# A change to a kernel

A Trainium2 kernel in raw Bass. Each change is traced through the code before it is run; then its result is given, and at the end why.

## The inputs

From the reference program:

~~~python
D_MODEL = 1024
BATCH = 1
SEQ = 512
DEPTH = 2
HEAD_DIM = 64
N_A_LAYERS = DEPTH // 2
N_B_LAYERS = DEPTH - N_A_LAYERS
MAIN_W = (3 * D_MODEL) // 4
DIFF_HEADS = MAIN_W // (2 * HEAD_DIM)
DIFF_W = DIFF_HEADS * 2 * HEAD_DIM
SB_HEADS = MAIN_W // HEAD_DIM
SB_W = SB_HEADS * HEAD_DIM
MEM_HEADS = 4
MEM_LEN = 256
MEM_W = D_MODEL - MAIN_W
MEM_HEAD_DIM = MEM_W // MEM_HEADS
MIX_W = DIFF_W + MEM_W
A_IN = 3 * DIFF_W + MEM_W + MIX_W
B_IN = SB_W + MEM_W + MIX_W
ROPE_DIM = HEAD_DIM // 4
ROPE_THETA = 500000.0
BLOCK = 128
EPS = 1e-6
CHUNK = 64
GM_WIDTH = 1024
GM_GROUPS = 4
GM_BLOCK = 128
MLA_HEADS = 8
MLA_NOPE = 128
MLA_ROPE = 64
MLA_VDIM = 128
MLA_QK_DIM = MLA_NOPE + MLA_ROPE
MLA_Q_RANK = 384
MLA_KV_RANK = 256
MLA_WIDTH = MLA_HEADS * MLA_VDIM
ROPE_THETA_2 = 10000.0
Q_BLOCK = 128
LRU_WIDTH = 1280
LRU_BLOCKS = 16
LRU_BW = LRU_WIDTH // LRU_BLOCKS
LRU_C = 8.0
CONV_W = 4
N_IN = sum(IN_SIZES)
_drawn_inputs = setup_inputs
def setup_inputs(seed=0):
    out = dict(first_inputs(seed))
    for name, value in second_inputs(seed + 1).items():
        if name != "x":
            out[name + "_2"] = value
    return out
def setup_inputs(seed=0):
    import zlib
    import numpy as np
    out = dict(_drawn_inputs(seed))
    spreads = {}
    factors = {'a_q_norm': 4.754,
     'a_k_norm': 4.111,
     'a_lambda_q1': 3.3,
     'a_lambda_k2': 8.0,
     'a_subln': 3.773,
     'kv_norm': 5.679,
     'b_norm': 5.498,
     'mem_norm': 8.0,
     'mem_q_norm': 8.0,
     'mem_k_norm': 8.0,
     'gm_ln_g_2': 40.288,
     'gm_ln_b_2': 42.424,
     'gm_bs_2': 36.8,
     'mla_q_norm_g_2': 23.371,
     'mla_kv_norm_g_2': 22.996,
     'lru_b_a_2': 64.0,
     'lru_b_x_2': 64.0,
     'post_norm_g_2': 23.032,
     'lru_conv_w_2': 4.9,
     'lru_conv_b_2': 8.0,
     'lru_w_a_2': 8.0,
     'lru_w_x_2': 8.0,
     'lru_lambda_2': 8.0,
     'w_proj_c_2': 4.444}
    for name, (base, spread) in spreads.items():
        noise = np.random.default_rng([zlib.crc32(name.encode()), seed]).standard_normal(out[name].shape)
        drawn = base * np.exp(spread * noise) if base else spread * noise
        out[name] = __import__('jax').numpy.asarray(drawn.astype(out[name].dtype))
    for name, factor in factors.items():
        out[name] = (out[name] * factor).astype(out[name].dtype)
    return out
~~~

## The kernel

This version passes the check below. Parts that the changes do not touch are left out, as marked.

~~~python
import math
import numpy as np
import concourse.bass as bass
from concourse import mybir
FP32 = mybir.dt.float32
FP32R = mybir.dt.float32r
INT32 = mybir.dt.int32
BF16 = mybir.dt.bfloat16
ACT = mybir.ActivationFunctionType
ALU = mybir.AluOpType
AX_X = mybir.AxisListType.X
P = 128
SEQ, DM = 512, 1024
KT = DM // P
TB = SEQ // P
HD = 64
# ... lines 17 to 22 left out
LAYERS = 2
LH = 8
QR, KVR = 3, 2
# ... lines 26 to 28 left out
EPS = 1e-6
# ... lines 30 to 32 left out
RAWS, RING = 2, 5
# ... lines 34 to 44 left out
def names(prefix, n):
    return [f"{prefix}{i}" for i in range(n)]
# ... lines 47 to 72 left out
def beside_latent():
    gate = lambda t: [(2, None)] * 3 + [(2, ("zb", t))]
# ... lines 75 to 106 left out
    def mark(self, kind, *keys):
        sem = self.sem(kind)
        self.counts[kind] += 1
        for key in keys:
            self.plan[key, self.section] = (kind, self.counts[kind])
        return sem, 1
    def after(self, *key):
        if not self.rehearsed:
            return self.sem("rehearsal"), 1
        kind, count = self.rehearsed[key, self.section]
        return self.sem(kind), count
# ... lines 118 to 124 left out
        return key if key[0] in self.COUNTED else (self.part, *key)
    def mark(self, kind, *keys):
        return self.signals.mark(kind, *[self.named(k) for k in keys])
    def after(self, *key):
        return self.signals.after(*self.named(key))
def build(nc, stream, x_in, mem_in, pos_in, const_in, tables_in, first_in, layer_in, rows_in, ws_in, out, plans):
    base = -(-nc.sbuf_base // 64) * 64
    cursor = [0]
    def place(name, at, shape, dt=FP32):
        size = int(np.prod(shape[1:]))
        assert base + 4 * (at + size) <= nc.sbuf_usable_end, name
        return nc.alloc_sbuf_tensor_at(name, shape, dt, offset=base + 4 * at)
# ... lines 137 to 151 left out
    sq = sb("sq", [P, 2, SEQ])
    std = sb("std", [P, 2, SEQ])
    at_var = cursor[0]
    half_var = sb("half_var", [P, SEQ])
    tmp = sb("tmp", [P, SEQ])
    small = sb("small", [P, 64])
# ... lines 158 to 161 left out
    raw = sb("raw", [P, 2, SEQ])
    nrm = sb("nrm", [P, 2, SEQ])
    rot = sb("rot", [P, 2, SEQ])
    gate = sb("gate", [P, 2, SEQ])
    at_y = cursor[0]
# ... lines 167 to 186 left out
    kr, v2 = place("kr", at_y + 5120, [P, SEQ]), place("v2", at_y + 5632, [P, TB, DM])
    merged = place("merged", at_0, [P, KT, SEQ])
    gv = place("gv", at_0 + 4608, [P, TB, DM])
    ws, bs = place("ws", at_0 + 8704, [P, 4, P]), place("bs", at_0 + 9216, [P, 4 * P])
    rows = place("rows", at_y + 8 * 2 * SEQ, [P, 2, DM])
    xpad, state = place("xpad", at_raw, [P, 2, 1024]), place("state", at_0 + 4608, [P, LT, SEQ])
# ... lines 193 to 198 stand in the diff
    proj = [bank("proj0"), bank("proj1")]
    stat, turned = bank("stat"), bank("turned")
    score = [bank("score0"), bank("score1")]
    ptp, mix = bank("ptp"), bank("mix")
    apart = (score + proj, [ptp, turned])
    beside = (score + [turned, proj[1]], [ptp, ptp])
    def c(name, n=P):
        return const[:, CONST_COLS[name]:CONST_COLS[name] + n]
# ... lines 207 to 210 left out
    def lc(l, name, i=0):
        return lcols[:, l, LAYER_COLS[name] + i:LAYER_COLS[name] + i + 1]
# ... lines 213 to 215 left out
    landed = [nc.alloc_semaphore(f"slot_landed{p}") for p in range(RING)]
# ... lines 217 to 222 left out
    cols_loaded = nc.alloc_semaphore("cols_loaded")
# ... lines 224 to 226 left out
    first = Part(signals, "first")
    layers = [Part(signals, l) for l in range(LAYERS)]
# ... lines 229 to 265 left out
    def run(kinds, ahead, now, after, begin=None, at=0):
# ... lines 267 to 288 left out
    def b_gate(t):
        return yf2[:, t, :] if t < 6 else qk[0][t - 6][:, :]
# ... lines 291 to 322 left out
    def gate_done(kind, z):
        if kind == "mla":
            return BESIDE_LATENT[z][1]
        done = gate_units(kind, z) // 8
# ... lines 327 to 329 left out
            self.n = dict.fromkeys(("job", "sq", "norm", "turn", "head", "step", "map", "unit", "tile", "gate"), 0)
        def next(self, what):
            self.n[what] += 1
            return self.n[what] - 1
# ... lines 334 to 361 left out
    def pe_program(pe):
# ... lines 363 to 386 left out
        def mm(o, lhsT, rhs, start, stop):
            return nc.tensor.matmul(o, lhsT, rhs, start=start, stop=stop)
# ... lines 389 to 398 left out
        def job_units(S, C, W, pairs, cols=SEQ, at=None, n=0):
            j = C.next("job")
            at = (j % 2 if n < 2 else n) if at is None else at
            bank_ = proj[at] if at < 2 else lru_bank(j, n)
# ... lines 403 to 405 left out
            for i, (name, lhsT, rhs, key) in enumerate(pairs):
                W.need(name)
                if key is not None:
                    pe.wait_ge(*S.after(*key))
# ... lines 410 to 416 left out
        def job(S, C, W, pairs, cols=SEQ, n=0):
# ... lines 418 to 425 left out
        def full(S, C, W, name, src, key, cols=SEQ, release_=True):
            s = W.slot(name)
            job(S, C, W, [(name, s(k * P, k * P + P), both(src, k, 0, cols), key(k) if key else None)
                          for k in range(KT)], cols)
            if release_:
                W.finish(name)
        def tokens(S, C, W, slots, src, key, width, blocks, first_tile=0, reads=False, places=None):
            j0 = C.n["job"]
            per = SLOT // width
            for n, name in enumerate(slots):
                s = W.slot(name)
                W.need(name)
                for b in range(blocks):
                    if n == 0 and places:
                        pe.wait_ge(*S.after("read", last_at.get(places[b], j0 - 1)))
# ... lines 441 to 444 left out
                    for k in range(per):
                        tile = first_tile + n * per + k
                        if b == 0 and key:
                            pe.wait_ge(*S.after(*key(tile)))
# ... lines 449 to 451 left out
                            release(W, begun)
                    if n == len(slots) - 1:
                        ins.then_inc(*S.mark("projected", ("job", C.next("job"))))
                        plans["released", j0 + b] = W.gone
# ... lines 456 to 462 stand in the diff
                return mm(token_bank(j0 + b, b)[:, :], W.slot(slots[b])(k * P, k * P + P)[w], src[:, k, v, :], start, stop)
            for b in ahead:
                W.need(slots[b])
                if b == 0:
                    pe.wait_ge(*S.after(*(("h_upper", *key(0)[1:-1]) if key(0)[0] == "h" else key(0))))
                hold(S, j0 + b, b)
                begun = term(b, 0, 0, 0, True)
                term(b, 0, 1, 0)
                if b == 0:
                    release(W, begun)
            pe.wait_ge(*S.after(*key(0)))
# ... lines 474 to 479 stand in the diff
                        continue
                    begun = term(b, k, 0, 0)
                    term(b, k, 0, 1)
                    ins = term(b, k, 1, 0, stop=k == KT - 1)
                    if k == KT - 1:
                        release(W, begun)
                        ins.then_inc(*S.mark("projected", ("job", C.next("job"))))
                        plans["released", j0 + b] = W.gone
                        W.finish(slots[b])
                for b in range(len(slots)):
                    if joins[b] != k:
                        continue
                    W.need(slots[b])
                    hold(S, j0 + b, b)
                    for q in range(k + 1):
                        for w, v in TERMS:
                            term(b, q, w, v, q == 0 and (w, v) == TERMS[0])
        def squares(S, C, weights, n, cols=SEQ, between=None):
            m = C.next("norm")
            if m:
                pe.wait_ge(*S.after("sums_used", m - 1))
            if between:
                between(0)
            for i in range(n):
                if between and i + 1 < n:
                    between(i + 1)
                t = C.next("sq")
# ... lines 507 to 521 stand in the diff
                    .then_inc(*S.mark("summed", ("sq_used", i), *([("sums", m)] if i == t else [])))
        def turn(S, C, swap, n):
            m = C.next("turn")
            pe.wait_ge(*S.after("nrm", n))
            if m:
                pe.wait_ge(*S.after("turned_used", m - 1))
            mm(turned[:, :], swap, nrm[:, n % 2, :], True, True).then_inc(*S.mark("turned", ("turned", m)))
        def heads(S, C, W, jobs, rotate, cols=SEQ, together=None, between=None):
# ... lines 530 to 560 left out
        def attention(S, C, parts, after=(), gates=None, begin=None, part=None):
# ... lines 562 to 590 left out
            def now(previous, kind, z, t, e, i):
                s = C.next("step")
                pe.wait_ge(*S.after("prob", s))
                at_bank, bank_ = copied_from(part, kind, z, s)
# ... lines 595 to 600 left out
                src = prob2[:, s % 4, :] if kind == "mla" else prob1[:, 2 * (s % 4) + (kind == "stick"), :]
# ... lines 602 to 639 left out
        S, C = first, Counts()
        W = Stream()
# ... lines 642 to 657 left out
        for l, s in enumerate("ab"):
            t_ = "a" if s == "a" else "kv"
            hkey = lambda k, t_=t_: ("h", t_, k)
# ... lines 661 to 667 left out
                nc.tensor.matmul(ptp[:, 0:2], c("ones")[0:HD, :], small[0:HD, 8:10], start=True, stop=True)\
# ... lines 669 to 671 left out
            else:
# ... lines 673 to 681 left out
                hkey = lambda k: ("h", "b", k)
                heads(S, C, W, [lambda n=n: full(S, C, W, n, h, hkey) for n in names("b.qm", 2)], 0,
                      between=lambda: full(S, C, W, "b.q0", h, hkey))
# ... lines 685 to 722 left out
                next(gates)
            def outs(d):
                if d == 0:
                    group(S, C, W, names(f"{s}.out", 4), y, lambda k: ("y", s, k))
                elif d >= 4:
# ... lines 728 to 755 stand in the diff
                    r, a = up_slot(b0 + k)
                    w = W.slot(f"up{r}")
                    pairs.append((f"up{r}", w(a * P, a * P + P), both(y, first_in_ + k, 0, SEQ), None))
                yield from job_units(S, C, W, pairs, at=at, n=place)
                if up_slot(b0 + n)[0] > r:
# ... lines 761 to 766 left out
            pe.wait_ge(*S.after("c", QR - 1))
# ... lines 768 to 778 left out
            def second_pair():
# ... lines 780 to 783 left out
                pe.wait_ge(*S.after("read", last_at[4]))
# ... lines 785 to 843 left out
            def lru_gates(half):
# ... lines 845 to 853 left out
                for g in range(2):
                    jobs = []
# ... lines 856 to 874 left out
                jobs = [opened(8), opened(9)]
                def across(pairs, start, stop):
                    for n, (g, k) in pairs:
                        w = block(12 + n)
                        for term, (u, v) in enumerate(TERMS):
                            for low in range(2):
                                rows_ = slice(HD * low, HD * low + HD)
                                j, bank_ = jobs[(g + low) % 2]
# ... lines 883 to 891 left out
                                elif (n, term) == (pairs[-1][0], 2):
                                    ins.then_inc(*S.mark("rows_summed", ("rows_summed", half)))
# ... lines 894 to 897 left out
                pe.wait_ge(*S.after("rows_summed", half))
# ... lines 899 to 908 left out
            for d in range(KT):
                pairs = []
                for k in range(LT):
                    n = LT * d + k
                    w = W.slot(f"c.proj{n // 8}")
                    pairs.append((f"c.proj{n // 8}", w(n % 8 * P, n % 8 * P + P), both(y, k, 0, SEQ),
                                  ("y", "c", k) if d == 0 else None))
                job(S, C, W, pairs)
# ... lines 917 to 925 stand in the diff
            for d in range(SUMMED):
                mm(sum_bank(d), c("ident"), x[:, d, :], True, False)
            for d in range(SUMMED):
                pe.wait_ge(*S.after("scaled", d))
                mm(sum_bank(d), c("ident"), mixed[:, d, :], False, True).then_inc(*S.mark("added_x", ("x_sum", d)))
    def act_program(act):
# ... lines 932 to 937 left out
        def feed(upto):
            for p in range(fed[0], min(upto, SLOTS)):
                act.wait_ge(*slot_arrival(p))
                if p >= RING:
                    act.wait_ge(slots_used, p + 1 - RING)
                nc.scalar.activation(upper[:, p % RING, :], slot_source(p), ACT.Copy).then_inc(split_upper, 1)
                fed[0] = p + 1
        wanted = [0]
        def next_job(S, C, later=False):
            j = C.next("job")
            wanted[0] = plans.get(("released", j + 1 if later == "gate" else j), 0) + RING
            if not later:
                feed(wanted[0])
# ... lines 951 to 957 stand in the diff
                plans["squares_at", tag] = C.n["sq"]
            for i, (src, key) in enumerate(srcs):
                if jobs and i + 1 < len(srcs):
                    between(i + 1)
                    next_job(S, C, i + 1 == len(srcs) - 1)
                t = C.next("sq")
                if t >= 2:
                    act.wait_ge(*S.after("sq_used", t - 2))
# ... lines 966 to 984 stand in the diff
                    act.wait_ge(*S.after("half_var_used", m - 1 - half))
                nc.scalar.activation(half_var[:, half * cols:half * cols + cols], stat[:, 0:cols], ACT.Identity,
                                     bias=small[:, 1:2], scale=-0.5 * scale).then_inc(*S.mark("rooted", ("sums_used", m)))
        def root_ended(S, C, cols=SEQ, square=None):
            m = C.n["norm"] - 1
            act.wait_ge(*S.after("ln_var", m))
            nc.scalar.activation(std[:, m % 2, 0:cols], std[:, m % 2, 0:cols], ACT.Exp, scale=-0.5)\
                .then_inc(*S.mark("rooted", ("std", m)))
            if square is not None:
                act.wait_ge(*S.after("std", m))
                nc.scalar.activation(square, std[:, m % 2, 0:cols], ACT.Square).then_inc(*S.mark("rooted", ("std_sq", m)))
        def heads(S, C, n, cols=SEQ, together=False, between=None):
            for i in range(n + 1):
                if i < n:
                    j, k, t = next_job(S, C), C.next("head"), C.next("sq")
                    bank_ = token_bank(j, i if together and i < 4 else 0)
# ... lines 1001 to 1003 left out
                    nc.scalar.activation(raw[:, k % 2, 0:cols], bank_[:, 0:cols], ACT.Copy)\
                        .then_inc(*S.mark("raw_copied", ("raw", k)))
                    if t >= 2:
                        act.wait_ge(*S.after("sq_used", t - 2))
                    nc.scalar.activation(sq[:, t % 2, 0:cols], bank_[:, 0:cols], ACT.Square)\
                        .then_inc(*S.mark("squared", ("sq", t), ("read", j)))
# ... lines 1010 to 1013 left out
        def take(S, C, dst, func=ACT.Copy, cols=SEQ, keys_=(), waits=(), block=0, bank_=None, used=True, later=False, **more):
            j = next_job(S, C, later)
            if func != ACT.Copy:
                loaded[0] = None
            act.wait_ge(*S.after("job", j))
            for key in waits:
                act.wait_ge(*S.after(*key))
            src = token_bank(j, block) if bank_ is None else bank_
            nc.scalar.activation(dst, src[:, 0:cols], func, **more)\
                .then_inc(*S.mark("taken", *([("read", j)] if used else []), *keys_))
        def take_gate(S, C, func, block=0):
# ... lines 1025 to 1027 left out
        def attention(S, C, kinds, after=(), gates=None, begin=None, behind=lambda: None, part=None):
# ... lines 1029 to 1043 left out
            def exps(kind, z, t, e, i):
# ... lines 1045 to 1047 left out
                for m in range(maps(kind)):
                    b = at.map[kind] + z * maps(kind) + m
                    act.wait_ge(*S.after("max", b))
                    nc.scalar.activation(prob(kind, s, m)[:, 0:n], scores4[b % 4][:, 0:n], ACT.Exp,
                                         bias=small[:, 16 + b % 4:17 + b % 4],
                                         scale=(P + HD) ** -0.5 if kind == "mla" else HD ** -0.5,
# ... lines 1054 to 1079 left out
        S, C = first, Counts()
        act.wait_ge(consts_loaded, 16 * N_CONSTS)
        act.wait_ge(*S.after("eps"))
        def memory_key(i):
            k = C.next("head")
            take(S, C, raw[:, k % 2, 0:MEM], cols=MEM, keys_=[("raw", k)], waits=[("raw_used", k - 2)])
# ... lines 1086 to 1109 left out
        for l, s in enumerate("ab"):
# ... lines 1111 to 1134 left out
            if s == "a":
                act.wait_ge(*S.after("lam_summed"))
                nc.scalar.activation(small[:, 10:12], ptp[:, 0:2], ACT.Exp).then_inc(*S.mark("lam_exps", ("lam_exps",)))
# ... lines 1138 to 1143 left out
            def mix_square(kind, t):
                k = C.next("sq")
                act.wait_ge(*S.after("mix", t))
                if k >= 2:
                    act.wait_ge(*S.after("sq_used", k - 2))
                nc.scalar.activation(sq[:, k % 2, :], mix[:, :], ACT.Square)\
                    .then_inc(*S.mark("squared", ("sq", k)))
# ... lines 1151 to 1157 left out
            def silu(t):
                loaded[0] = None
                act.wait_ge(*S.after("raw_gate", s, t))
                nc.scalar.activation(yf1[:, t, :], yf1[:, t, :], ACT.Silu).then_inc(*S.mark("taken", ("silu", s, t)))
# ... lines 1162 to 1172 left out
            loaded[0] = None
            take(S, C, yf1[:, KT - 1, :], ACT.Silu, keys_=[("silu", s, KT - 1)], bank_=proj[0], later=True)
            for t in range(1 if s == "a" else MT, MT + 1):
                silu(t)
            if s == "a":
# ... lines 1178 to 1212 stand in the diff
                take(S, C, qn(hd)[:, :])
            for hd in range(2):
                take(S, C, kn(hd)[:, :], keys_=[("qk", 0)])
            def second_pair():
                take(S, C, qn(2)[:, :], bank_=ptp)
                take(S, C, qn(3)[:, :], bank_=proj[0])
# ... lines 1219 to 1225 stand in the diff
                    act.wait_ge(*S.after("b_raw", t))
                    for k in (t - 1, t):
                        nc.scalar.activation(b_gate(k), b_gate(k), ACT.Silu).then_inc(*S.mark("taken", ("silu", "b", k)))
                silus.clear()
            def latent_beside(kind, item):
                what, t = item
                if what == "zb":
                    old = [("score", map0 + 23)] if t >= 6 else []
                    if t % 2 == 0:
                        take(S, C, b_gate(t), bank_=proj[0], later=True, keys_=[("b_raw", t)], waits=old)
                        return
                    take(S, C, b_gate(t), bank_=proj[0], later=True, keys_=[("b_raw", t)], waits=old)
                    silus.append(t)
                    return
                old = ("score", map0 + 8 * (t // 2) - 9)
                if what == "q":
# ... lines 1242 to 1247 stand in the diff
            def out_and_merge():
                for d in range(KT):
                    take_gate(S, C, ACT.Sigmoid)
                    next_job(S, C)
            act.wait_ge(*S.after("unit", C.n["unit"] - 1))
            act.wait_ge(*S.after("mix_used", 2 * MT + 4 + (LH // 2) * (l + 1) - 1))
            if l < LAYERS - 1:
                act.dma_start(rot[:, :, :], tables_in).then_inc(cols_loaded, 16)
# ... lines 1256 to 1262 left out
            for b in range(TB):
                act.wait_ge(*S.after("gv_var", b))
                loaded[0] = None
                nc.scalar.activation(small[:, 34 + 4 * b:35 + 4 * b], small[:, 33 + 4 * b:34 + 4 * b], ACT.Sqrt,
                                     bias=small[:, 0:1]).then_inc(*S.mark("gv_root", ("gv_std", b)))
            for d in range(KT):
                take(S, C, raw[:, d % 2, :], keys_=[("u", d)], waits=[("u_used", d - 2)] if d >= 2 else [])
# ... lines 1270 to 1275 left out
            nc.scalar.activation(lam8[:, 0, :], lam8[:, 0, :], ACT.Exp, scale=-1.0).then_inc(*S.mark("rates", ("rate1",)))
            act.wait_ge(*S.after("rate1"))
            nc.scalar.activation(lam8[:, 0, :], lam8[:, 0, :], ACT.Ln, bias=1.0).then_inc(*S.mark("rates", ("rate2",)))
# ... lines 1279 to 1283 left out
            act.wait_ge(*S.after("std_used", C.n["norm"] - 1))
            for half in range(2):
                t0 = 5 * half
                for n in range(10):
                    t = t0 + (n % 4 if n < 8 else 4)
                    bank_ = lru_bank(C.n["job"], n)
                    if n in (0, 1, 2, 3, 8):
                        take(S, C, state[:, t, :], ACT.Sigmoid, keys_=[("r", t)], bias=lc(l, "b_a", t), bank_=bank_)
                    else:
                        take(S, C, ig[:, t % 4, :], ACT.Sigmoid, keys_=[("ig", t)],
                             waits=[("gx", t - 4)] if t >= 4 else [], bias=lc(l, "b_x", t), bank_=bank_)
# ... lines 1295 to 1315 left out
            for t in range(LT):
                take(S, C, sq[:, t % 2, :], ACT.Silu, keys_=[("z_gate", t)], waits=[("z_gate_used", t - 2)] if t >= 2 else [])
# ... lines 1318 to 1321 left out
            for d in range(KT):
                j, t = next_job(S, C), C.next("sq")
                act.wait_ge(*S.after("job", j))
                nc.scalar.activation(mixed[:, d, :], proj[j % 2][:, :], ACT.Copy)\
                    .then_inc(*S.mark("raw_copied", ("wo", d)))
                if t >= 2 and d >= 2:
                    act.wait_ge(*S.after("sq_used", t - 2))
                nc.scalar.activation(sq[:, t % 2, :], proj[j % 2][:, :], ACT.Square)\
# ... lines 1330 to 1336 stand in the diff
                nc.scalar.activation(x[:, d, :], sum_bank(d), ACT.Copy).then_inc(*S.mark("taken", ("x", d)))
    def dve_program(dve):
        chain = [0]
        def link(S, ins, *keys_):
            chain[0] += 1
# ... lines 1342 to 1355 stand in the diff
                 ("half_var_used", m), *([] if into is None else [("std_used", m)]))
            return m, o
        def scaled(o, src, gain, s):
            return nc.vector.scalar_tensor_tensor(out=o, in0=src, scalar=gain, in1=s, op0=ALU.mult, op1=ALU.mult)
        def split(S, dst, src, *keys_):
# ... lines 1361 to 1365 left out
        def norm_in(S, C, dst, src, gain, tag, inv=None, cols=SEQ, keep=None, free=None, aside=lambda k: None, own=False):
            m, s = inv or inverse(S, C, cols, alone=1.0 / DM, into=keep)
            last = KT if inv is None or own else 0
            if C.n["job"] and not free:
                dve.wait_ge(*S.after("job", C.n["job"] - 1))
            for k in range(KT):
                if free:
                    dve.wait_ge(*S.after(*free(k)))
                used = [("std_used", m)] if keep is None and k == last - 1 else []
                if k == 0 and free is None:
                    link(S, scaled(dst[:, k, 0, 0:cols], src[:, k, 0:cols], gain(k), s), ("h_upper", *tag))
                    link(S, scaled(tmp[:, 0:cols], src[:, k, 0:cols], gain(k), s), *used)
                    link(S, nc.vector.tensor_tensor(dst[:, k, 1, 0:cols], tmp[:, 0:cols],
                                                    dst[:, k, 0, 0:cols].bitcast(FP32), ALU.subtract), ("h", *tag, k))
                else:
                    link(S, scaled(tmp[:, 0:cols], src[:, k, 0:cols], gain(k), s), *used)
                    split(S, dst[:, k, :, 0:cols], tmp[:, 0:cols], ("h", *tag, k))
# ... lines 1383 to 1389 stand in the diff
            dve.wait_ge(*S.after("turned", m))
# ... lines 1391 to 1402 stand in the diff
            for _ in head_units(S, C, dsts, gains, rotated, ready, cols):
                pass
        def head_units(S, C, dsts, gains, rotated, ready, cols=SEQ):
            n0 = C.n["head"]
            for i in range(len(dsts) + 2):
                if 0 <= i - 2 < rotated:
                    rotate(S, C, n0 + i - 2, dsts[i - 2], ready[i - 2])
                if i < len(dsts):
# ... lines 1411 to 1413 left out
                    dve.wait_ge(*S.after("raw", n))
# ... lines 1415 to 1418 left out
        def attention(S, C, finish, aside=lambda kind, z: None, gates=None):
# ... lines 1420 to 1422 left out
            def scale(kind):
# ... lines 1424 to 1484 left out
        S, C = first, Counts()
# ... lines 1486 to 1534 left out
        def memory(l):
            jobs = C.n["job"]
# ... lines 1537 to 1541 left out
        for l, s in enumerate("ab"):
# ... lines 1543 to 1568 left out
            else:
                units = memory(1)
                inv = norm_in(S, C, h, x, lambda k: fc("kv_norm", k), ("kv",), keep=gate[:, 0, :],
                              aside=lambda k: next(units) if k == 6 else None)
# ... lines 1573 to 1581 left out
            def diff_finish(t, tile):
                m = C.next("norm")
                w, dst = half_var[:, :], k1[:, t, :]
                dve.wait_ge(*S.after("std", m))
# ... lines 1586 to 1611 left out
            for k in range(MT if s == "a" else 0):
                dve.wait_ge(*S.after("silu", s, k))
# ... lines 1614 to 1623 left out
            for k in range(KT):
                if s == "a" and k in (4, 5):
                    C.next("job")
                j = C.next("job")
                dve.wait_ge(*S.after("job", j))
# ... lines 1629 to 1659 stand in the diff
                C.next("job")
                n = C.next("head")
                rotate(S, C, n, qr[:, t, :], ("tails_ready",))
            C.n["job"] += 2 * LH
            last_up = C.n["job"] - 5
# ... lines 1665 to 1674 left out
            def out_and_merge(s):
                for d in range(KT):
                    C.next("job")
                    g, j = C.next("gate"), C.next("job")
                    dve.wait_ge(*S.after("gate", g))
# ... lines 1680 to 1698 left out
            for b in range(TB):
                dve.wait_ge(*S.after("gv_std", b))
                sd = small[:, 34 + 4 * b:35 + 4 * b]
# ... lines 1702 to 1706 left out
            for d in range(KT):
# ... lines 1708 to 1711 left out
                bias = bs[:, d // 2 * P:d // 2 * P + P].unsqueeze(1).broadcast_to((P, TB, P))
# ... lines 1713 to 1727 left out
            for t in range(LT):
                C.next("job")
                dve.wait_ge(*S.after("xraw", t))
                src, dst = xpad[:, t % 2, :], tmp[:, :]
# ... lines 1732 to 1765 left out
                link(S, nc.vector.tensor_tensor(tmp[:, :], proj[j % 2][:, :], c_gate(d), ALU.mult), ("read", j))
# ... lines 1767 to 1770 left out
                add_square(S, C.n["norm"], "wo", d)
            m, sd = inverse(S, C, alone=1.0 / DM)
            for d in range(KT):
                dve.wait_ge(*S.after("wo", d))
                link(S, scaled(mixed[:, d, :], mixed[:, d, :], lc(l, "post", d), sd), ("scaled", d))
# ... lines 1776 to 1782 stand in the diff
        def _(sp):
            sp_program(sp)
        @block.gpsimd
        def _(pool):
            pool_program(pool)
# ... lines 1788 to 1796 left out
def constants():
# ... lines 1798 to 1814 left out
    inv = f(500000.0) ** (-np.arange(0, 16, 2, dtype=f) / f(16))
# ... lines 1816 to 1835 left out
def lay_out(a):
# ... lines 1837 to 1860 left out
    for l in range(LAYERS):
        f = {}
        u, v, za, cq, ckv, kr, zb, xc, zc, ga, gb, gc = np.split(a["w_in_2"][l], np.cumsum(sizes)[:-1], axis=1)
        put(f, "cq", full_tiles(cq))
        put(f, "ckv", full_tiles(ckv))
        f["kr"] = full_tiles(np.concatenate([kr, kr], 1))[0]
# ... lines 1867 to 1883 left out
        for half in range(2):
# ... lines 1885 to 1902 left out
        put(f, "wo", full_tiles(a["w_out_2"][l]))
# ... lines 1904 to 1932 left out
    plans = {}
# ... lines 1934 to 1939 left out
~~~

## The check

Each version is built for the chip and then run in the instruction-level simulator with its race detector on. The run must end, and the outputs must be finite and agree with the reference within bounds. A version can fail by a data race, a semaphore race, a deadlock, NaN or inf, wrong values, a read of memory that it has not written, or a refusal by the build. The simulator fills memory that was never written with NaN and refuses most reads of bytes that still belong to an earlier tile.

## Change 1, to the kernel above

~~~diff
--- before.py
+++ after.py
@@ -193,6 +193,9 @@
     ig = place("ig", at_sq, [P, 4, SEQ])
     late = place("late", at_y, [P, LT, 2, SEQ])
     mixed = place("mixed", at_0 + 4608, [P, KT, SEQ])
+    unscaled = [place("unscaled0", at_y + 8 * 2 * SEQ, [P, KT, 2, SEQ], FP32R),
+                place("unscaled1", at_y + 5 * 2 * SEQ, [P, KT, 2, SEQ], FP32R)]
+    latent_sq = place("latent_sq", at_y, [P, QR + KVR, SEQ])
     pos = place("pos", at_raw + 3 * SEQ, [P, SEQ])
     def bank(name):
         return nc.alloc_psum_tensor(name, [P, SEQ], FP32)
@@ -456,7 +459,7 @@
                     elif reads and b == blocks - 1:
                         ins.then_inc(*S.mark("tiles_read", ("tiles_read", n)))
                 W.finish(name)
-        def group(S, C, W, slots, src, key, joins=(0, 0, 0, 0)):
+        def group(S, C, W, slots, src, key, joins=(0, 0, 0, 0), aside=lambda k: None):
             j0 = C.n["job"]
             ahead = [b for b in range(len(slots)) if joins[b] == 0]
             def term(b, k, w, v, start=False, stop=False):
@@ -474,6 +477,7 @@
             for b in ahead:
                 term(b, 0, 0, 1)
             for k in range(1, KT):
+                aside(k)
                 pe.wait_ge(*S.after(*key(k)))
                 for b in range(len(slots)):
                     if joins[b] >= k:
@@ -507,15 +511,13 @@
                 pe.wait_ge(*S.after("sq", t))
                 ins = mm(stat[:, 0:cols], weights, sq[:, t % 2, 0:cols], i == 0, i == n - 1)
                 ins.then_inc(*S.mark("summed", ("sq_used", t), ("sums", m)))
-        def added_squares(S, C, tag, between):
+        def added_squares(S, C, tag, acc=None):
             m = C.next("norm")
             pe.wait_ge(*S.after("sums_used", m - 1))
-            for d in range(KT):
-                between(d)
             C.n["sq"] += KT
             t = C.n["sq"] - 1
             pe.wait_ge(*S.after("added", tag))
-            mm(stat[:, :], c("ones"), std[:, (m + 1) % 2, :], True, False)
+            mm(stat[:, :], c("ones"), std[:, (m + 1) % 2, :] if acc is None else acc, True, False)
             for i in (t - 1, t):
                 pe.wait_ge(*S.after("sq", i))
                 mm(stat[:, :], c("ones"), sq[:, i % 2, :], False, i == t)\
@@ -728,28 +730,39 @@
                     if s == "a" and d < 6:
                         memory_keys(1, d - 4)
                     full(S, C, W, f"{s}.out{d}", y, None)
-            added_squares(S, C, s, outs)
-        def latent_sum(tag, n, src):
+            for d in range(KT):
+                outs(d)
+            if s == "a":
+                added_squares(S, C, s)
+        def latent_sum(tag, src):
             m = C.next("norm")
             pe.wait_ge(*S.after("sums_used", m - 1))
-            C.n["sq"] += n
             pe.wait_ge(*S.after("added", tag))
             mm(stat[:, :], c("ones"), src, True, True).then_inc(*S.mark("summed", ("sums", m)))
         for l in range(LAYERS):
             S = layers[l]
             W.enter(LAYER, NF + l * NL)
             hkey = lambda k: ("h", k)
-            group(S, C, W, names("ckv", KVR) + names("cq", QR)[:2], h, hkey)
-            full(S, C, W, "cq2", h, hkey)
-            latent_sum("ckv", KVR, raw[:, 1, :])
-            full(S, C, W, "kr", h, None)
-            full(S, C, W, "zb0", h, None)
-            latent_sum("cq", QR, raw[:, 0, :])
+            u = unscaled[l]
+            def stream_sums(k):
+                if l == 0 and k == 1:
+                    added_squares(first, C, "b")
+                elif l and k == KT - 1:
+                    added_squares(layers[l - 1], C, "x", half_var[:, :])
+            group(S, C, W, names("ckv", KVR) + names("cq", QR)[:2], u, lambda k: ("u", k), (0, 1, 0, 0), stream_sums)
+            full(S, C, W, "cq2", u, None)
+            latent_sum("ckv", raw[:, 1, :])
+            full(S, C, W, "kr", u, None)
+            full(S, C, W, "zb0", h, hkey)
+            full(S, C, W, "zb1", h, None)
+            if l == 0:
+                latent_sum("cq", raw[:, 0, :])
             C.next("head")
             turn(S, C, c("swap_b"), C.n["head"] - 1)
-            full(S, C, W, "zb1", h, None)
             for g in range(2):
                 tokens(S, C, W, [f"uv{g}"], y, (lambda k: ("c", k)) if g == 0 else None, 512, TB, QR)
+                if l and g == 0:
+                    latent_sum("cq", raw[:, 0, :])
             def up_units(b0, n, first_in_, at=None, place=0):
                 pairs = []
                 for k in range(n):
@@ -917,9 +930,10 @@
                 W.finish_at(W.at["c.proj0"] + LT * (d + 1) // 8)
             for at in range(4, 8):
                 pe.wait_ge(*S.after("read", last_at.pop(at)))
-            added_squares(S, C, "wo", lambda d: full(S, C, W, f"wo{d}", h, (lambda k: ("merged", k)) if d == 0 else None))
+            for d in range(KT):
+                full(S, C, W, f"wo{d}", h, (lambda k: ("merged", k)) if d == 0 else None)
+            added_squares(S, C, "wo")
             if l < LAYERS - 1:
-                squares(S, C, c("ones"), KT)
                 continue
             for at in (2, 3):
                 pe.wait_ge(*S.after("read", last_at.pop(at)))
@@ -951,7 +965,10 @@
             return j
         def feed_one():
             feed(min(fed[0] + 1, wanted[0]))
-        def squares(S, C, srcs, scale, cols=SEQ, jobs=False, tag=None, between=lambda i: None):
+        def unscaled_upper(l, k):
+            nc.scalar.activation(unscaled[l][:, k, 0, :], x[:, k, :], ACT.Copy, scale=lc(l, "pre", k))\
+                .then_inc(*layers[l].mark("upper_rounded", ("u_upper", k)))
+        def squares(S, C, srcs, scale, cols=SEQ, jobs=False, tag=None, between=lambda i: None, behind=lambda i: None):
             if jobs:
                 tables()
                 next_job(S, C)
@@ -966,19 +983,20 @@
                 if key is not None:
                     act.wait_ge(*S.after(*key))
                 nc.scalar.activation(sq[:, t % 2, 0:cols], src, ACT.Square).then_inc(*S.mark("squared", ("sq", t)))
+                behind(i)
             if jobs:
                 feed(wanted[0])
             root(S, C, scale, cols, alone=cols == SEQ)
-        def root(S, C, scale, cols=SEQ, half=0, alone=False):
-            root_begun(S, C, scale, cols, half, alone)
+        def root(S, C, scale, cols=SEQ, half=0, alone=False, eps=True):
+            root_begun(S, C, scale, cols, half, alone, eps)
             root_ended(S, C, cols)
-        def root_begun(S, C, scale, cols=SEQ, half=0, alone=False):
+        def root_begun(S, C, scale, cols=SEQ, half=0, alone=False, eps=True):
             m = C.next("norm")
             act.wait_ge(*S.after("sums", m))
             if m >= 2:
                 act.wait_ge(*S.after("std_used", m - 2))
             tables()
-            nc.scalar.activation(std[:, m % 2, 0:cols], stat[:, 0:cols], ACT.Ln, bias=small[:, 0:1], scale=scale)\
+            nc.scalar.activation(std[:, m % 2, 0:cols], stat[:, 0:cols], ACT.Ln, bias=small[:, 0:1] if eps else 0.0, scale=scale)\
                 .then_inc(*S.mark("rooted", ("ln_var", m)))
             if not alone:
                 if m > half:
@@ -1178,35 +1196,53 @@
                 act.wait_ge(*S.after("unit", C.n["unit"] - 1))
                 act.dma_start(memraw[:, :, :], mem_in).then_inc(mem_loaded, 16)
             squares(S, C, [(x[:, k, :], ("x", s, k)) for k in range(KT)], 1.0 / DM, jobs=True, tag=(first.part, s),
-                    between=lambda i: memory_key(i) if s == "a" and i in (4, 5) else None)
+                    between=lambda i: memory_key(i) if s == "a" and i in (4, 5) else None,
+                    behind=lambda i: unscaled_upper(0, i) if s == "b" else None)
         act.dma_start(rot[:, :, :], tables_in).then_inc(cols_loaded, 16)
         for l in range(LAYERS):
             S, loaded[0] = layers[l], None
             tables()
-            plans["squares_at", (l, "c")] = C.n["sq"]
-            for n in range(QR + KVR):
+            feed(plans.get(("released", C.n["job"]), 0) + RING)
+            def round_tile(k):
+                act.wait_ge(*S.after("h_scaled", k))
+                nc.scalar.activation(h[:, k, 0, :], nrm[:, k % 2, :], ACT.Copy)\
+                    .then_inc(*S.mark("upper_rounded", ("h_upper", k)))
+            def take_latent(n):
                 k = QR + n if n < KVR else n - KVR
-                j, t = next_job(S, C), C.next("sq")
+                j = next_job(S, C)
                 bank_ = token_bank(j, n if n < 4 else 0)
                 act.wait_ge(*S.after("job", j))
                 nc.scalar.activation(craw[:, k, :], bank_[:, :], ACT.Copy)\
                     .then_inc(*S.mark("raw_copied", ("craw", k)))
-                if t >= 2:
-                    act.wait_ge(*S.after("sq_used", t - 2))
-                nc.scalar.activation(sq[:, t % 2, :], bank_[:, :], ACT.Square)\
-                    .then_inc(*S.mark("squared", ("sq", t), ("read", j)))
-            root(S, C, 1.0 / (P * KVR), alone=True)
+                nc.scalar.activation(latent_sq[:, n, :], bank_[:, :], ACT.Square)\
+                    .then_inc(*S.mark("squared", ("latent_sq", n), ("read", j)))
+            if l == 0:
+                for k in range(KT):
+                    round_tile(k)
+            for n in range(4):
+                take_latent(n)
+            if l:
+                round_tile(0)
+            take_latent(4)
+            root(S, C, 1.0 / (P * KVR), alone=True, eps=False)
+            if l:
+                for k in range(1, KT):
+                    round_tile(k)
             head0 = C.n["head"]
             def take_head():
                 k = C.next("head")
                 take(S, C, nrm[:, k % 2, :], keys_=[("nrm", k)], waits=[("nrm_used", k - 2)] if k >= head0 + 2 else [])
-            take_head()
-            root(S, C, 1.0 / (P * QR), alone=True)
+            next_job(S, C)
+            C.next("head")
             for t in range(2):
-                take(S, C, b_gate(t), ACT.Silu, keys_=[("silu", "b", t)])
+                take(S, C, b_gate(t), keys_=[("b_raw", t)])
+            if l == 0:
+                root(S, C, 1.0 / (P * QR), alone=True, eps=False)
             for g in range(2):
                 for b in range(TB):
                     take(S, C, v2[:, b, g * 512:g * 512 + 512], keys_=[("values_ready",)], block=b)
+                if l and g == 0:
+                    root(S, C, 1.0 / (P * QR), alone=True, eps=False)
             for t in range(LH // 2):
                 take_head()
             for hd in range(2):
@@ -1219,7 +1255,7 @@
                 take(S, C, kn(2)[:, :], bank_=mix)
                 take(S, C, kn(3)[:, :], bank_=stat, keys_=[("qk", 1)])
             map0 = C.n["map"]
-            silus = []
+            silus = [1]
             def pair_of_silus():
                 for t in silus:
                     loaded[0] = None
@@ -1242,6 +1278,7 @@
                     take(S, C, qn(t)[:, :], bank_=proj[0], later=True, waits=[old])
                 else:
                     take(S, C, kn(t)[:, :], bank_=proj[0], later=True, waits=[old], keys_=[("qk", t // 2)])
+            pair_of_silus()
             attention(S, C, ["mla"], gates=latent_beside, begin=second_pair, behind=pair_of_silus)
             latent_beside("mla", BESIDE_LATENT[-1][1])
             pair_of_silus()
@@ -1330,7 +1367,8 @@
                     .then_inc(*S.mark("squared", ("sq", t), ("read", j)))
             root(S, C, 1.0 / DM, alone=True)
             if l < LAYERS - 1:
-                squares(S, C, [(x[:, k, :], ("x", k)) for k in range(KT)], 1.0 / DM)
+                plans["squares_at", (l, "x")] = C.n["sq"]
+                squares(S, C, [(x[:, k, :], ("x", k)) for k in range(KT)], 1.0 / DM, behind=lambda k: unscaled_upper(l + 1, k))
                 continue
             for d in range(SUMMED):
                 act.wait_ge(*S.after("x_sum", d))
@@ -1342,14 +1380,16 @@
             ins.then_inc(*S.mark("vector", ("v", chain[0]), *keys_))
             dve.wait_ge(*S.after("v", chain[0]))
         step = link
-        def inverse(S, C, cols=SEQ, half=0, alone=None, into=None):
+        def inverse(S, C, cols=SEQ, half=0, alone=None, into=None, eps=EPS, minus_half=None):
             m = C.next("norm")
             r, w = std[:, m % 2, 0:cols], half_var[:, half * cols:half * cols + cols]
+            minus_half = w if minus_half is None else minus_half
             if alone is not None:
                 dve.wait_ge(*S.after("ln_var", m))
-                link(S, nc.vector.tensor_scalar(w, stat[:, 0:cols], -0.5 * alone, -0.5 * EPS, ALU.mult, ALU.add), ("sums_used", m))
+                link(S, nc.vector.tensor_scalar(minus_half, stat[:, 0:cols], -0.5 * alone, -0.5 * eps, ALU.mult, ALU.add),
+                     ("sums_used", m))
             dve.wait_ge(*S.after("std", m))
-            link(S, nc.vector.tensor_tensor(w, w, r, ALU.mult))
+            link(S, nc.vector.tensor_tensor(w, minus_half, r, ALU.mult))
             link(S, nc.vector.tensor_tensor(w, w, r, ALU.mult))
             o = r if into is None else into
             link(S, nc.vector.scalar_tensor_tensor(out=o, in0=w, scalar=1.5, in1=r, op0=ALU.add, op1=ALU.mult),
@@ -1383,7 +1423,13 @@
                 aside(k)
             return m, s
         def next_norm(S, C):
-            return inverse(S, C, alone=1.0 / DM)
+            return inverse(S, C, alone=1.0 / DM, minus_half=gate[:, 1, :])
+        def unscaled_lower(l, k):
+            S = layers[l]
+            dve.wait_ge(*S.after("u_upper", k))
+            link(S, nc.vector.scalar_tensor_tensor(out=unscaled[l][:, k, 1, :], in0=x[:, k, :], scalar=lc(l, "pre", k),
+                                                   in1=unscaled[l][:, k, 0, :].bitcast(FP32), op0=ALU.mult, op1=ALU.subtract),
+                 ("u", k))
         def rotate(S, C, n, dst, *keys_):
             m = C.next("turn")
             t = nrm[:, n % 2, :]
@@ -1391,12 +1437,12 @@
             link(S, nc.vector.tensor_tensor(tmp[:, :], turned[:, :], rot[:, 1, :], ALU.mult), ("turned_used", m))
             link(S, nc.vector.tensor_tensor(t, t, rot[:, 0, :], ALU.mult))
             step(S, nc.vector.tensor_tensor(dst, t, tmp[:, :], ALU.add), ("nrm_used", n), *keys_)
-        def add_square(S, m, tag, i):
+        def add_square(S, m, tag, i, acc=None):
             if not 1 <= i < KT - 2:
                 return
             t = plans.get(("squares_at", (S.part, tag)), 0) + i
             dve.wait_ge(*S.after("sq", t))
-            acc = std[:, (m + 1) % 2, :]
+            acc = std[:, (m + 1) % 2, :] if acc is None else acc
             link(S, nc.vector.tensor_tensor(acc, sq[:, (t - 1) % 2, :] if i == 1 else acc, sq[:, t % 2, :], ALU.add),
                  ("sq_used", t), *([("sq_used", t - 1)] if i == 1 else []), *([("added", tag)] if i == KT - 3 else []))
         def heads(S, C, dsts, gains, rotated, ready, cols=SEQ):
@@ -1629,31 +1675,57 @@
                 step(S, nc.vector.tensor_tensor(x[:, k, :], x[:, k, :], token_bank(j, k if k < 4 else 0)[:, :], ALU.add),
                      ("read", j), ("x", s, k))
                 add_square(S, C.n["norm"], s, k - 1)
+                if s == "b" and k:
+                    unscaled_lower(0, k - 1)
+        unscaled_lower(0, KT - 1)
         inv = next_norm(S, C)
         for l in range(LAYERS):
             S = layers[l]
-            norm_in(S, C, h, x, lambda k: lc(l, "pre", k), (), inv, own=True)
-            dve.wait_ge(cols_loaded, 16 * (l + 1))
-            C.n["job"] += QR + KVR
-            sq0 = plans.get(("squares_at", (l, "c")), 0)
+            m, inv_std = inv
+            def lower_tile(k):
+                dve.wait_ge(*S.after("h_upper", k))
+                link(S, nc.vector.tensor_tensor(h[:, k, 1, :], nrm[:, k % 2, :], h[:, k, 0, :].bitcast(FP32), ALU.subtract), ("h", k))
+            def scaled_stream():
+                dve.wait_ge(*S.after("job", C.n["job"] - 1))
+                for k in range(KT):
+                    link(S, scaled(nrm[:, k % 2, :], x[:, k, :], lc(l, "pre", k), inv_std), ("h_scaled", k))
+                    if k:
+                        lower_tile(k - 1)
+                lower_tile(KT - 1)
             def add_latent(tag, acc, a, n):
-                for t in range(sq0 + a + 1, sq0 + a + n):
-                    two = t == sq0 + a + 1
-                    dve.wait_ge(*S.after("sq", t))
-                    link(S, nc.vector.tensor_tensor(acc, sq[:, (t - 1) % 2, :] if two else acc, sq[:, t % 2, :], ALU.add),
-                         ("sq_used", t), *([("sq_used", t - 1)] if two else []),
-                         *([("added", tag)] if t == sq0 + a + n - 1 else []))
-            add_latent("ckv", raw[:, 1, :], 0, KVR)
-            add_latent("cq", raw[:, 0, :], KVR, QR)
-            for name, a, n in (("ckv", QR, KVR), ("cq", 0, QR)):
-                m, sd = inverse(S, C, alone=1.0 / (P * n))
+                for i in range(n):
+                    dve.wait_ge(*S.after("latent_sq", a + i))
+                    done = [("added", tag)] if i == n - 1 else []
+                    if i == 0:
+                        link(S, nc.vector.scalar_tensor_tensor(out=acc, in0=gate[:, 1, :], scalar=-2.0 * EPS * n,
+                                                               in1=latent_sq[:, a, :], op0=ALU.mult, op1=ALU.add), *done)
+                    else:
+                        link(S, nc.vector.tensor_tensor(acc, acc, latent_sq[:, a + i, :], ALU.add), *done)
+            def latents(name, a, n):
+                m, sd = inverse(S, C, alone=1.0 / (P * n), eps=0.0)
                 for k in range(a, a + n):
                     dve.wait_ge(*S.after("craw", k))
                     link(S, scaled(craw[:, k, :], craw[:, k, :], lc(l, name, k - a), sd), ("std_used", m))
                     split(S, y[:, k, :, :], craw[:, k, :], ("c", k))
-            C.next("job")
-            n = C.next("head")
-            dve.wait_ge(*S.after("nrm", n))
+            if l == 0:
+                scaled_stream()
+                add_latent("ckv", raw[:, 1, :], 0, KVR)
+            else:
+                add_latent("ckv", raw[:, 1, :], 0, KVR)
+                scaled_stream()
+            C.n["job"] += QR + KVR
+            j, n = C.next("job"), C.next("head")
+            dve.wait_ge(*S.after("job", j))
+            link(S, nc.vector.tensor_tensor(nrm[:, n % 2, :], proj[j % 2][:, :], inv_std, ALU.mult),
+                 ("nrm", n), ("read", j), ("std_used", m))
+            if l == 0:
+                add_latent("cq", raw[:, 0, :], KVR, QR)
+                latents("ckv", QR, KVR)
+            else:
+                latents("ckv", QR, KVR)
+                add_latent("cq", raw[:, 0, :], KVR, QR)
+            latents("cq", 0, QR)
+            dve.wait_ge(cols_loaded, 16 * (l + 1))
             rotate(S, C, n, kr[:, :], ("tails_ready",))
             C.n["job"] += 2 * TB + LH
             for t in range(LH // 2):
@@ -1776,7 +1848,11 @@
                 if l == LAYERS - 1 and d < SUMMED:
                     continue
                 step(S, nc.vector.tensor_tensor(x[:, d, :], x[:, d, :], mixed[:, d, :], ALU.add), ("x", d), ("std_used", m))
+                if l < LAYERS - 1 and d:
+                    unscaled_lower(l + 1, d - 1)
+                    add_square(S, C.n["norm"], "x", d - 1, half_var[:, :])
             if l < LAYERS - 1:
+                unscaled_lower(l + 1, KT - 1)
                 inv = next_norm(S, C)
     with nc.Block() as block:
         @block.sync
~~~

### Trace

1. Hunks, in order.
- Placement: `unscaled0` covers words `at_y`+8192..16384, `unscaled1` `at_y`+5120..13312, `latent_sq` `at_y`..+2560.
- `group` gains `aside`. `added_squares` loses `between` and gains `acc`.
- PE layer start: the group, `cq2` and `kr` read `u`; `zb0` and `zb1` read `h`. The b and x sums move inside the group, and `cq`'s sum moves after tokens g=0 for l=1.
- PE tail: the `wo` jobs run first, and the x `squares` call goes.
- ACT: `unscaled_upper`, `behind`, `eps`, `round_tile`, `take_latent`, late silus, squares of x tagged `"x"`.
- DVE: `minus_half` in `gate[:, 1, :]`, `unscaled_lower`, `scaled_stream`, a new `add_latent`, `kr` scaled on DVE, `cols_loaded` wait moved, x accumulator in `half_var`.

2. Algebra. Is normalising unscaled latents still right? `next_norm` leaves gate1 = -0.5(var+EPS). `scalar=-2.0 * EPS * n` turns it into n·EPS·(var+EPS) per partition. The ones matmul sums 128 partitions and `scale=1/(P*n)` divides, leaving mean(l²)+EPS(var+EPS). That is the wanted denominator divided by inv². Both `eps=False` and `eps=0.0` avoid a second epsilon. `kr` is multiplied by `inv_std`, and `zb` still comes from scaled `h`. Values agree.

3. `unscaled0` while stream b still runs. In stream b `y` holds eight tiles of 2·512 words in use, ending at `at_y`+8192, exactly where `unscaled0` begins, so the remaining `b.out` jobs read other bytes. `v2` (5632..9728) overlaps its start, but `v2` is written by ACT after the `uv` jobs, which PE issues after every u read. The Trainium skill's TensorE page says matmuls complete in program order, so a completed `uv` job covers them. `rows` shares 8192..10240; `v2` also shares words with `rows`, so its load already has to follow attention.

4. `unscaled1` over `late` (10 tiles, 0..10240). The first upper write waits `("x", k)`, which follows `scaled`, the wo sums and all wo jobs, hence after the `c.proj` reads. `kr` at 5120..5632 is written by `rotate` after `turn`, later on PE than the last u read. Closed.

5. `latent_sq` against `y[:, 0..2]`. ACT writes it after a latent job completes, past all earlier y reads. `latents("ckv")` writes tiles 3 and 4, words 3072..5120, above 2560. `latents("cq")` overwrites 0..3072 only after `add_latent("cq")`, and `link` waits for each DVE instruction.

6. DVE against ACT in the x loop of layer 0. At d=2, `unscaled_lower(1)` needs square 1, whose slot comes from wo's squares, released by PE. Then `add_square` i=1 marks squares 0 and 1 used. At d=3, lower(2) needs square 2, which needs `sq_used` 0: present. At d=7, lower(6) needs `sq_used` 4, marked at d=5. The final lower(7) needs `sq_used` 5, marked at d=6. PE later consumes 6 and 7. No cycle. In stream b, `add_square(k-1)` precedes `unscaled_lower(0, k-1)`, which is easier.

7. Could the group stall while ACT sits in `root`? For stream b, ACT's last `feed(wanted[0])` reaches released+5 slots; with out7 the oldest held, that is out7, ckv0, ckv1, cq0, cq1. The group needs ckv0, cq0, cq1 ahead and ckv1 at k=1, all inside five. At l=0, k=1, PE waits `added b` and squares 6 and 7, none of which needs that group. At l=1, k=7, `added x` depends only on ACT squares and DVE. `sums_used` m-1 is wo's inverse. Both sums complete.

8. `joins=(0, 1, 0, 0)`: at k=1, b=1 is skipped by `joins[b] >= k`, then holds its bank and replays q=0,1 over TERMS, with start on the first term. At k=7 it stops like the others. Four latent jobs are complete sums.

9. ACT order for l=1: four latents, `round_tile(0)`, cq2, root ckv, tiles 1 to 7. DVE: ckv accumulation (latent_sq 0,1), `scaled_stream`, kr. Tile 0 needs only those two squares. Root ckv needs `added ckv` and PE past cq2; neither needs tiles 1..7. PE waits on h only at `zb0`. For l=0 all eight tiles come first, and cq2's bank frees at the first latent's square. `zb1`'s bank needs kr's read by DVE, issued after the stream. Then `latent_sum("cq")` for l=1 comes after tokens g=0, whose keys are c3 and c4 from `latents("ckv")`; ACT takes the root after those four v2 copies. Orders match.

10. `nrm` reuse: `scaled` at k=2 rewrites slot 0 after `lower_tile(0)`, which waited `h_upper`, so ACT's read is over too. The kr write follows `lower_tile(7)`. The first later `take_head` has no `nrm_used` wait, but its job waited `c`, produced by DVE after all this.

11. std slots: cq's root waits `std_used` of the stream norm, now marked on the kr multiply, the last reader of `inv_std`. ckv takes the other slot. The x accumulator avoids the slot wo still reads by using `half_var`; `inverse` overwrites it only after `("std", m)`, which follows PE's sum.

12. Does the removed silu lose its read order? `silus = [1]` makes `pair_of_silus` wait `b_raw` 1 and process 0 and 1. `b_raw` 0 has a smaller count on the same `taken` semaphore, so it is covered. The `("silu", "b", k)` keys survive.

13. Operands: ACT writing FP32R in SBUF with a `[P, 1]` scale and DVE with two SBUF tensors and a column scalar are ordinary forms. `lc(l, "pre")` was already read before `cols_loaded`; the guard on `lcols` lies in left-out lines. Rotation tables are still waited for before `rotate`. The places of `craw`, the gates and the top of the `at_y` area are left out too, so an alias there or the space limit cannot be settled.

14. Weighing: counters, slots and aliases that are printed all close. The riskiest new access is `unscaled1` over `late`, closed by ACT's `("x", k)` wait. What remains are unseen placements. The forecast is a pass.

Verdict before the run: it passes the check (chance of passing: 77 in 100).

### Result

The version failed with a data race.

~~~text
RaceCondition: Single-core race (core 0)
READ(raw_65) without proper synchronization with prior op WRITE(raw_65) which is Activation instruction #835, but this READ is only synchronized with Activation instructions through #833.
Prior Instruction I-15872 : ACT Activation wait:S[run_vector]>=1057 out=[dt.float32@raw_65_set+512:[[1024, 128], [1, 512]]] in=[dt.float32@proj0_set:[[512, 128], [1, 512]], 0, 1, 0] func=ActivationFunctionType.Copy  update:S[run_taken]++1
Current Instruction I-20246 : DVE TensorTensor wait:S[run_vector]>=1066 out=[dt.float32@tmp_61_set:[[512, 128], [1, 512]]] in=[dt.float32@tmp_61_set:[[512, 128], [1, 512]], dt.float32@raw_65_set+512:[[1024, 128], [1, 512]]] op=AluOpType.mult  update:S[run_vector]++1
~~~

## Trying a fix

The message names `raw[:, 1, :]`: Activation #835, itself waiting for `run_vector` 1057, copies `proj0` there and increments `run_taken`. A DVE multiply, waiting only for `run_vector` 1066, reads it while synchronised through #833. The copy matches `take(S, C, raw[:, d % 2, :], keys_=[("u", d)], ...)`; the left-out DVE reader likely waits `S.after("u", d)`. The change's `unscaled_lower` marks `("u", k)` in the same layer part. `mark` stores one value per key and section, so one mark replaces the other. The message fits the DVE mark surviving: the old wait then gets an early `vector` count instead of `taken`. A repair can give the two events separate keys. Renaming the new producer and the group's key does so and leaves the old handshake alone. The other new keys show no such clash in print.

~~~diff
--- before.py
+++ after.py
@@ -750,5 +750,5 @@
                 elif l and k == KT - 1:
                     added_squares(layers[l - 1], C, "x", half_var[:, :])
-            group(S, C, W, names("ckv", KVR) + names("cq", QR)[:2], u, lambda k: ("u", k), (0, 1, 0, 0), stream_sums)
+            group(S, C, W, names("ckv", KVR) + names("cq", QR)[:2], u, lambda k: ("u_split", k), (0, 1, 0, 0), stream_sums)
             full(S, C, W, "cq2", u, None)
             latent_sum("ckv", raw[:, 1, :])
@@ -1430,5 +1430,5 @@
             link(S, nc.vector.scalar_tensor_tensor(out=unscaled[l][:, k, 1, :], in0=x[:, k, :], scalar=lc(l, "pre", k),
                                                    in1=unscaled[l][:, k, 0, :].bitcast(FP32), op0=ALU.mult, op1=ALU.subtract),
-                 ("u", k))
+                 ("u_split", k))
         def rotate(S, C, n, dst, *keys_):
             m = C.next("turn")
~~~

With `u_split` for the latent input, `("u", d)` again names only ACT's copy, so its reader gets the `taken` count of that write. PE still waits for the same DVE instructions as before. No semaphore, increment or placement is added, so counts and space stay put. The remaining risk is a second fault behind the stop, such as layer 1's `unscaled1` or its `half_var` accumulator meeting a left-out access. The printed orders there close, so a pass is more likely. Chance of passing: 82 in 100.

The patched version passed the check.

The pass confirms that separate keys remove the reported race and that the simulator finds no second fault behind it; the patched version was not run on a chip. The patch cures the fault: the reader of `raw` gets its ACT count back, and PE keeps its wait on the DVE split. It takes back no part of the change. The reader's wait on `("u", d)` was inferred, since its lines are left out. The patch changes only the name of the other key, so the pass bears that inference out.

## Why change 1 failed

The deciding rule is in the code: `mark` executes `self.plan[key, self.section] = (kind, self.counts[kind])`, and `after` returns whatever entry remains. `named` adds at most the part, so equal keys from different engines in one layer and section share an entry. Before the change, ACT's `take` was the one printed producer of `("u", d)`, and that protected the copy.

A chip would be exposed as well: the Trainium skill's architecture page says engines run in parallel and synchronise only through semaphores, so DVE could read old `raw` bytes.

The trace in hindsight. No step compared the new keys with existing ones. Step 1 listed placements, changed helpers and moved work but not the key `("u", k)`, and steps 7 to 9 followed the group's order without asking whether that key was already marked. Step 14's "counters, slots and aliases that are printed all close" leaves out this key, which does not close; its "What remains are unseen placements" is false for the same reason.

The printed code showed the clash: `keys_=[("u", d)]` in ACT's loop over `KT`, with `waits=[("u_used", d - 2)]` implying a consumer. Which engine program is built last is not printed, but neither order helps. If DVE's mark wins, the reader of `raw` loses its ACT wait. If ACT's wins, the group waits for a `taken` count from far later in the same layer, which itself follows the group: a deadlock, not run.

The access that step 14 called riskiest, `unscaled1` over `late`, is unchanged in the patched version, which passed; step 4's order for it holds.

To carry over. When a change adds event keys to a table that maps a key to one semaphore count, search every engine's marks for that name; a duplicate that stands for a different event silently redirects one set of waits if both events are waited for.
